# A change to a kernel

A Trainium2 kernel in Tile for eight cores. Each change is traced through the code before it is run; then its result is given, and at the end why.

## The inputs

From the reference program:

~~~python
D_MODEL = 1024
BATCH = 1
SEQ = 128
DEPTH = 1
DEC_BATCH = 1
DEC_SEQ = 512
PAST_LEN = 256
GRID_W = 64
POS_BASE = 10000.0
EPS = 1e-6
HG_HEADS = 4
HG_DK = 128
HG_DV = 128
HG_WIDTH = HG_HEADS * HG_DV
HG_CHUNK = 16
SG_GROUPS = 4
SG_WIDTH = 512
SG_GROUP_DIM = SG_WIDTH // SG_GROUPS
SG_CHUNK = 128
POOL_WINDOWS = (2, 4, 8, 16)
POOL_WIDTH = 512
POOL_GROUP_DIM = POOL_WIDTH // len(POOL_WINDOWS)
N_BRANCH = 3
IN_COLS = 5 * HG_WIDTH + 2 * SG_WIDTH + POOL_WIDTH + N_BRANCH * D_MODEL
D_FF = 2816
CONV_WIDTH = 3
N_MOD = 6
kernel_name = "hybrid_hgrn2_sgmlp_pool_diffusion_step"
_drawn_inputs = setup_float32
def setup_float32(seed: int = 0) -> dict:
    key = jax.random.key(0)
    ks = jax.random.split(key, 32)
    f32 = jnp.float32
    nrm = lambda k, shape, s: jax.random.normal(k, shape, f32) * s
    D = D_MODEL
    return {
        'x_prompt': nrm(ks[0], (BATCH, SEQ, D), 1.0),
        'x_sample': nrm(ks[1], (DEC_BATCH, DEC_SEQ, D), 1.0),
        'c': nrm(ks[2], (DEC_BATCH, D), 1.0),
        'state_hgrn': nrm(ks[3], (DEC_BATCH, DEPTH, 2, HG_HEADS, HG_DK, HG_DV), 0.5),
        'c_ctx': nrm(ks[4], (D,), 1.0),
        'norm_mix': 1.0 + nrm(ks[5], (DEPTH, D), 0.05),
        'norm_ffn': 1.0 + nrm(ks[6], (DEPTH, D), 0.05),
        'w_ada': nrm(ks[7], (DEPTH, D, N_MOD * D), 0.5 * D ** -0.5),
        'b_ada': nrm(ks[8], (DEPTH, N_MOD * D), 0.02),
        'w_in': nrm(ks[9], (DEPTH, D, IN_COLS), D ** -0.5),
        'lb_logits': nrm(ks[10], (DEPTH, 2, HG_WIDTH), 0.5),
        'hg_norm': 1.0 + nrm(ks[11], (DEPTH, HG_DV), 0.05),
        'w_branch_hg': nrm(ks[12], (DEPTH, HG_WIDTH, D), HG_WIDTH ** -0.5),
        'w_branch_sg': nrm(ks[13], (DEPTH, SG_WIDTH, D), SG_WIDTH ** -0.5),
        'w_branch_pool': nrm(ks[14], (DEPTH, POOL_WIDTH, D), POOL_WIDTH ** -0.5),
        'w_out': nrm(ks[15], (DEPTH, D, D), D ** -0.5),
        'sg_norm': 1.0 + nrm(ks[16], (DEPTH, SG_WIDTH), 0.05),
        'sg_w': nrm(ks[17], (DEPTH, SG_GROUPS, SG_CHUNK, SG_CHUNK), SG_CHUNK ** -0.5),
        'sg_b': 1.0 + nrm(ks[18], (DEPTH, SG_GROUPS, SG_CHUNK), 0.1),
        'pool_w': nrm(ks[19], (DEPTH, len(POOL_WINDOWS), POOL_GROUP_DIM, POOL_GROUP_DIM), POOL_GROUP_DIM ** -0.5),
        'pool_scale': 1.0 + nrm(ks[20], (DEPTH, POOL_WIDTH), 0.1),
        'ffn_up': nrm(ks[21], (DEPTH, D, 2 * D_FF), D ** -0.5),
        'ffn_conv_w': nrm(ks[22], (DEPTH, CONV_WIDTH, 2 * D_FF), CONV_WIDTH ** -0.5),
        'ffn_conv_b': nrm(ks[23], (DEPTH, 2 * D_FF), 0.02),
        'ffn_down': nrm(ks[24], (DEPTH, D_FF, D), D_FF ** -0.5),
        'final_norm': 1.0 + nrm(ks[25], (D,), 0.05),
    }
def setup_float32(seed=0):
    import zlib
    import numpy as np
    out = dict(_drawn_inputs(seed))
    spreads = {}
    factors = {'state_hgrn': 25.202,
     'norm_ffn': 4.078,
     'hg_norm': 8.0,
     'sg_norm': 8.0,
     'sg_b': 5.271,
     'pool_scale': 4.014,
     'ffn_conv_b': 8.0}
    for name, (base, spread) in spreads.items():
        noise = np.random.default_rng([zlib.crc32(name.encode()), seed]).standard_normal(out[name].shape)
        drawn = base * np.exp(spread * noise) if base else spread * noise
        out[name] = __import__('jax').numpy.asarray(drawn.astype(out[name].dtype))
    for name, factor in factors.items():
        out[name] = (out[name] * factor).astype(out[name].dtype)
    return out
def setup_inputs():
    return {k: jnp.asarray(v).astype(jnp.bfloat16) for k, v in setup_float32(0).items()}
~~~

## The kernel

This version passes the check below. Parts that the changes do not touch are left out, as marked.

~~~python
import numpy as np
import ml_dtypes
import concourse.bass as bass
from concourse import mybir
F32 = mybir.dt.float32
BF = mybir.dt.bfloat16
U16 = mybir.dt.uint16
I32 = mybir.dt.int32
AF = mybir.ActivationFunctionType
ALU = mybir.AluOpType
G8 = [list(range(8))]
D = 1024
EPS = 1e-6
NLEV = 7
def input_shard_spec():
    return {}
def _consts():
    bf = ml_dtypes.bfloat16
    t = np.arange(128)
    s_, t_ = np.meshgrid(t, t, indexing="ij")
    T = np.zeros((NLEV + 2, 128, 128), np.float32)
    M = np.zeros((6, 128, 32), np.uint16)
    for lv in range(NLEV):
        B = 128 >> lv
        m = (t_ // B) * B + B // 2 - 1
        right = (t_ % B) >= B // 2
        T[lv] = np.where(right, (s_ > m) & (s_ <= t_), (s_ > t_) & (s_ <= m))
    T[NLEV] = s_ <= t_
    T[NLEV + 1] = s_ > t_
    u, v = np.meshgrid(np.arange(32), np.arange(32), indexing="ij")
    for n, B in enumerate((32, 16, 8, 4, 2)):
        M[n] = np.tile((u // B == v // B) & (u % B < B // 2) & (v % B >= B // 2), (4, 1))
    M[5] = np.tile(u == v, (4, 1))
# ... lines 34 to 42 left out
    for c in range(8):
        d, w = c % 2, (2, 4, 8, 16)[c // 2]
        def full(n):
            a = np.zeros((n, n), np.float32)
            for q in range(n):
                lo, hi = max(q - w // 2, 0), min(q + w // 2, n)
                a[lo:hi, q] = 1.0 / (hi - lo)
                a[q, q] -= 1.0
            return a
# ... lines 52 to 62 left out
def kernel(tc, ins, outs):
# ... lines 64 to 68 left out
    sp = nc.sync.partition_id()
# ... lines 70 to 72 left out
    V, A, P, T = nc.vector, nc.scalar, nc.gpsimd, nc.tensor
    NT, NM = (NLEV + 2) * 128, 6 * 32
    SET6 = "natural_log_exp_and_others"
    def dep(a, b, sync=False):
        tc.add_manual_dep(a.ins, b.ins.name, mybir.DependencyInfo(
            mybir.DependencyClass.Sync if sync else mybir.DependencyClass.NoSync, mybir.DependencyReason.DATA),
            reason="order")
    last = {}
    def load(out, in_, after=None, eng=None):
        eng = eng or nc.sync
        i = eng.dma_start(out=out, in_=in_)
        if id(eng) in last:
            dep(i, last[id(eng)])
        last[id(eng)] = i
        if after is not None:
            dep(i, after, True)
        return i
    import contextlib
    st = contextlib.ExitStack()
    with st:
        cp = st.enter_context(tc.sbuf_pool(name="const", bufs=1))
        wp = st.enter_context(tc.sbuf_pool(name="wts", bufs=1))
        wk = st.enter_context(tc.sbuf_pool(name="work", bufs=1))
# ... lines 96 to 99 left out
        xo = p0.tile([80, D], BF, name="xo")
        pos_t = p0.tile([80, D], BF, name="pos_t")
        rowsA = cp.tile([16, 128], BF, name="rowsA")
        idt = cp.tile([128, 128], BF, name="idt")
# ... lines 104 to 112 left out
        wada_v = ins["w_ada"][0].rearrange("(k p) c -> p k c", p=128)
        wadaA = wb.tile([128, 8, 256], BF, name="wadaA")
        load(wadaA[:], wada_v[:, :, bass.ds(sp * 256, 256)])
        badaA = cp.tile([1, 256], BF, name="badaA")
        load(badaA[:], ins["b_ada"][:, bass.ds(sp * 256, 256)])
        rows = cp.tile([64, 128], BF, name="rows")
        RO = {}
# ... lines 120 to 126 left out
        NR = r0
        win = ins["w_in"][0].rearrange("(k p) c -> p k c", p=128)
        wf = wb.tile([128, 8, 128], BF, name="wf")
        wq = wb.tile([128, 8, 128], BF, name="wq")
        wi = wb.tile([128, 8, 320], BF, name="wi")
        wg = wb.tile([128, 8, 512], BF, name="wg")
# ... lines 133 to 135 left out
        CA = cp.tile([128, NT + NM + 128 + 768], U16, name="CA")
# ... lines 137 to 142 left out
        ones = cp.tile([128, 128], BF, name="ones")
        V.memset(ones[:], 1.0)
        eps = cp.tile([128, 1], F32, name="eps")
        V.memset(eps[:], EPS)
        def gather(src, dst, pat="R p f -> S p R f"):
            with tc.collective(replica_groups=G8, shared_outs=[dst], sems=1) as cc:
                inc = cc.remote_dma_broadcast_einops(dst, src, remote_sem=cc.sems[0], repeat=pat)
                cc.wait_inc(cc.sems[0], inc, acquire=[dst])
        def a2a(src, dst, pat="R p S f -> S p R f"):
            with tc.collective(replica_groups=G8, shared_outs=[dst], sems=1) as cc:
                inc = cc.remote_dma_broadcast_einops(dst, src, remote_sem=cc.sems[0], rearrange=pat)
                cc.wait_inc(cc.sems[0], inc, acquire=[dst])
        def bc(ap, n):
            return ap.unsqueeze(2).to_broadcast([ap.shape[0], ap.shape[1], n])
        vec = cp.tile([128, 64], F32, name="vec")
        hT_own = None
        xT = wk.tile([128, 8, 80], F32, name="xT")
        hT = wk.tile([128, 8, 640], BF, name="hT", tag="hT")
        cw = cp.tile([128, 6, 4], F32, name="cw")
        wsT = cp.tile([128, 128], BF, name="wsT")
        bcol = cp.tile([128, 1], F32, name="bcol")
        modA = wk.tile([128, 2, 8, 2], F32, name="modA")
        modB = wk.tile([128, 4, 8, 2], F32, name="modB")
        sc = wk.tile([128, 8, 2], BF, name="sc")
        A1 = wk.tile([128, 8, 2], F32, name="A1")
        xf = wk.tile([80, D], BF, name="xf")
        xgr = [p0.tile([128, 8, 328 - 8 * h], BF, name=f"xg{h}") for h in range(2)]
        xgs = [t[:, :, 0:320].rearrange("p r (k t) -> p r k t", k=4) for t in xgr]
        xhTs = [wk.tile([128, 328 - 8 * h], BF, name=f"xhT{h}") for h in range(2)]
        with tc.psum_pool(name="ps0", bufs=1) as ps0:
            pr = ps0.tile([128, 16], BF, name="pr")
            wt0 = ps0.tile([128, 512], F32, name="wt0")
            T.matmul(wt0[:, 0:64], lhsT=ones[:], rhs=ones[:, bass.ds(tpid % 2 * 64, 64)], start=True, stop=True)
            T.transpose(pr[:], rowsA[:], idt[:16, :16])
            vc = wk.tile([128, 16], F32, name="vc")
            ivc = V.tensor_copy(vc[:], pr[:])
            ec = wk.tile([128, 16], F32, name="ec")
# ... lines 180 to 188 left out
            sq = p0.tile([80, D], BF, name="sq")
            ss = wk.tile([80, 1], F32, name="ss")
# ... lines 191 to 194 left out
            xh = p0.tile([80, D], BF, name="xh")
            pm = ps0.tile([128, 2, 2], F32, name="pm")
# ... lines 197 to 203 left out
            for h in range(2):
                V.tensor_scalar(xh[:, h * 512:h * 512 + 512], xf[:, h * 512:h * 512 + 512], ss[:], None, op0=ALU.mult)
                px = ps0.tile([128, 4, 80], BF, name=f"px{h}")
# ... lines 207 to 210 left out
            pv = ps0.tile([128, 64], BF, name="pv")
# ... lines 212 to 233 left out
            s0 = cp.tile([128, 128], BF, name="s0")
# ... lines 235 to 240 left out
            wadaB = wb.tile([128, 8, 512], BF, name="wadaB")
            sgw = cp.tile([128, 128], BF, name="sgw")
            load(sgw[:], ins["sg_w"][0][bass.ds(hs, 1), :, :].rearrange("a t s -> t (a s)"))
            rows2 = cp.tile([1, 128], BF, name="rows2")
            load(rows2[:], ins["sg_b"][0][bass.ds(hs, 1), :])
            vgain = cp.tile([128, 64], BF, name="vgain")
            load(vgain[:], ins["sg_norm"][0][bass.ds(sp * 64, 64)].partition_broadcast(128))
            crows = cp.tile([4, 704], BF, name="crows")
# ... lines 249 to 255 left out
        o_snd = wk.tile([128, 8, 80], BF, name="o_snd")
        o_rcv = wk.tile([128, 8, 80], BF, name="o_rcv")
        sg_snd = wk.tile([64, 8, 80], BF, name="sg_snd")
        sg_rcv = wk.tile([64, 8, 80], BF, name="sg_rcv")
        pz_snd = wk.tile([128, 8, 128], BF, name="pz_snd")
        pz_rcv = wk.tile([128, 8, 128], BF, name="pz_rcv")
        P.memset(pz_snd[64:128, :, 48:128], 0.0)
        g_snd = wk.tile([128, 3, 8, 80], BF, name="g_snd")
        thg = wk.tile([128, 3, 8, 80], BF, name="thg")
        hgate = wk.tile([128, 4, 80], F32, name="hgate")
        merged = wk.tile([128, 8, 80], BF, name="merged")
        A2 = wk.tile([128, 8, 2], F32, name="A2")
        wsg = wb.tile([64, 8, D], BF, name="wsg")
        wpl = wb.tile([64, 8, 128], BF, name="wpl")
        wbp = wb.tile([128, 4, D], BF, name="wbp")
        wbh = wb.tile([128, 4, D], BF, name="wbh")
        wo = wb.tile([128, 8, D], BF, name="wo")
        wu = wp.tile([128, 8, 2, 352], BF, name="wu")
        wd = wp.tile([128, 3, D], BF, name="wd")
        with tc.psum_pool(name="psX", bufs=1) as psX, tc.psum_pool(name="psB", bufs=2) as psB:
            zf = psX.tile([128, 5, 128], F32, name="zf", tag="x")
            zqs = psB.tile([128, 512], F32, name="zqs", tag="w")
            zqp = psB.tile([128, 128], F32, name="zqp", tag="w")
# ... lines 279 to 290 left out
            eq = p2.tile([128, 640], F32, name="eq")
# ... lines 292 to 294 left out
            e = p2.tile([128, 5, 128], F32, name="e")
# ... lines 296 to 299 left out
            L = p2.tile([128, 5, 128], F32, name="L")
            A.activation(L[:], e[:], AF.Ln, bias=1.0)
            Lb = p2.tile([128, 5, 128], BF, name="Lb")
            iLb = V.tensor_copy(Lb[:], L[:])
            f = p2.tile([128, 5, 128], F32, name="f")
            A.activation(f[:], L[:], AF.Exp, scale=-1.0)
            ktok = p2.tile([128, 5, 128], BF, name="ktok")
            V.tensor_tensor(ktok[:], e[:], f[:], op=ALU.mult)
            A.activation(eq[:], eq[:], AF.Exp, scale=-1.0)
            PM = p2.tile([128, 2, 640], BF, name="PM")
            q1 = vp % 2
            def slot(e_, lo, hi):
                return PM[:, bass.ds(e_, 1), lo:hi].rearrange("p a t -> p (a t)")
            for src, lo, hi in ((zqs, 0, 512), (zqp, 512, 640)):
                V.scalar_tensor_tensor(slot(1 - q1, lo, hi), src[:], float(128 ** -0.5), eq[:, lo:hi], op0=ALU.mult, op1=ALU.mult)
            pk = psB.tile([128, 5, 128], BF, name="pk", tag="w")
# ... lines 316 to 318 left out
            Eall = p2.tile([128, NLEV + 1, 640], BF, name="Eall")
            Ev = []
            for l0, l1 in ((0, 4), (4, 8)):
                Dp = psB.tile([128, 4, 128], F32, name="Dp", tag="d")
# ... lines 323 to 328 left out
            Wc = p2.tile([128, 5, 32], BF, name="Wc")
            V.memset(Wc[:], 0.0)
            def blocks(dst, g0, g1):
                for j in range(5):
                    for b in range(4):
                        c0 = j * 128 + b * 32
                        T.matmul(dst[b * 32:b * 32 + 32, j, :], lhsT=g0[:, c0:c0 + 32], rhs=g1[:, c0:c0 + 32], start=True, stop=True)
            X = psX.tile([128, 5, 128], F32, name="X", tag="x")
            for lv in range(NLEV):
                B = 128 >> lv
                Dp = psB.tile([128, 4, 128], F32, name="Dp", tag="d")
                for j in range(4):
                    T.matmul(Dp[:, j, :], lhsT=Lb[:, j, :], rhs=Tt[:, lv, :], start=True, stop=True)
                E = Eall[:, lv, :]
# ... lines 343 to 353 left out
                else:
                    W = psB.tile([128, 5, 32], F32, name="W", tag="w")
                    blocks(W, Gt, Gt)
                    V.copy_predicated(Wc[:], Mt[:, lv - 2, :].unsqueeze(1).to_broadcast([128, 5, 32]), W[:])
                if lv == 1:
                    Dp = psB.tile([128, 4, 128], F32, name="Dp", tag="d")
                    for j in range(4):
                        T.matmul(Dp[:, j, :], lhsT=Tt[:, NLEV + 1, :], rhs=Lb[:, j, :], start=True, stop=True)
                    kend = p2.tile([128, 5, 128], BF, name="kend")
                    A.activation(Eall[:, NLEV, 0:512], Dp[:].rearrange("p j t -> p (j t)"), AF.Exp, scale=-1.0)
                    V.tensor_tensor(kend[:].rearrange("p j t -> p (j t)"), Eall[:, NLEV, :], ktok[:].rearrange("p j t -> p (j t)"), op=ALU.mult)
                    pdc = psB.tile([128, 5, 2], F32, name="pdc", tag="w")
                    for j in range(5):
                        T.matmul(pdc[:, j, :], lhsT=Lb[:, j, :], rhs=ones[:, 0:2], start=True, stop=True)
                    dec = p2.tile([128, 10], F32, name="dec")
                    A.activation(dec[:], pdc[:].rearrange("p j s -> p (j s)"), AF.Exp, scale=-1.0)
                if lv == 4:
                    Dp = psB.tile([128, 4, 128], F32, name="Dp", tag="d")
                    for j in range(4):
                        T.matmul(Dp[:, j, :], lhsT=Lb[:, j, :], rhs=Tt[:, NLEV, :], start=True, stop=True)
                    qpre = p2.tile([128, 4, 128], BF, name="qpre")
                    A.activation(qpre[:], Dp[:], AF.Exp, scale=-1.0)
                    V.tensor_tensor(qpre[:].rearrange("p j t -> p (j t)"), qpre[:].rearrange("p j t -> p (j t)"), slot(1 - q1, 0, 512), op=ALU.mult)
                if lv == 2:
                    W = psB.tile([128, 5, 32], F32, name="W", tag="w")
                    blocks(W, PM[:, 0, :], PM[:, 1, :])
                    V.copy_predicated(Wc[:], Mt[:, 5, :].unsqueeze(1).to_broadcast([128, 5, 32]), W[:])
                    Ssb = p2.tile([128, 5, 128], BF, name="Ssb")
# ... lines 382 to 393 left out
            itok = p2.tile([128, 5, 128], BF, name="itok")
            ztok = p2.tile([128, 5, 192], BF, name="ztok")
            for j0, j1 in ((0, 4), (4, 5)):
                zi = psB.tile([128, 4, 128], F32, name="zi", tag="f")
# ... lines 398 to 401 left out
            for j0, j1 in ((0, 2), (2, 4), (4, 5)):
                zi = psB.tile([128, 2, 192], F32, name="zu", tag="f")
# ... lines 404 to 407 left out
            U = psB.tile([128, 4, 128], F32, name="U", tag="d")
            for j in range(4):
                T.matmul(U[:, j, :], lhsT=kend[:, j, :], rhs=itok[:, j, :], start=True, stop=True)
            Up = psB.tile([128, 128], F32, name="Up", tag="w")
            iU = T.matmul(Up[:], lhsT=kend[:, 4, :], rhs=itok[:, 4, :], start=True, stop=True)
            Sall = p2.tile([128, 4, 128], F32, name="Sall")
            tp = [q1 * 3, q1 + 1, 2 - q1, q1 * (-3) + 3]
            def dsl(t, e_):
                return t[:, bass.ds(e_, 1), :].rearrange("p a v -> p (a v)")
            i_ = V.tensor_copy(dsl(Sall, tp[0]), s0[:])
# ... lines 418 to 421 left out
            Sb = p2.tile([128, 4, 128], BF, name="Sb")
            V.tensor_copy(Sb[:], Sall[:])
            oT = psX.tile([128, 5, 128], F32, name="oT", tag="x")
# ... lines 425 to 429 left out
            sfin = wk.tile([128, 128], BF, name="sfin")
            V.tensor_copy(sfin[:], Up[:])
            uv = p2.tile([128, 5, 128], BF, name="uv")
# ... lines 433 to 435 left out
            vsq = p2.tile([128, 5, 64], F32, name="vsq")
            V.tensor_tensor(vsq[:], uv[:, :, 64:128], uv[:, :, 64:128], op=ALU.mult)
            vss = p2.tile([128, 5], F32, name="vss")
            ivss = V.tensor_reduce(vss[:], vsq[:], axis=mybir.AxisListType.X, op=ALU.add)
            vssa = p2.tile([128, 8, 5], F32, name="vssa")
            gather(vss[:], vssa[:])
            a2a(o_snd[:], o_rcv[:])
            pws = psB.tile([128, 128], BF, name="pws", tag="w")
            T.transpose(pws[:], sgw[:], idt[:])
            V.tensor_copy(wsT[:], pws[:])
            pb = psB.tile([128, 2], F32, name="pb", tag="w")
            T.matmul(pb[:], lhsT=rows2[:], rhs=ones[0:1, 0:2], start=True, stop=True)
            V.tensor_copy(bcol[:], pb[:, 0:1])
            ppl = psX.tile([64, 5, 128], F32, name="ppl", tag="x")
# ... lines 450 to 458 left out
            px2 = psB.tile([128, 8, 80], BF, name="px2", tag="w")
# ... lines 460 to 465 left out
            zg_ = psB.tile([128, 384], F32, name="zg_", tag="f")
# ... lines 467 to 470 left out
            tg = p2.tile([128, 384], F32, name="tg")
# ... lines 472 to 477 left out
            osum = wk.tile([128, 4, 80], F32, name="osum")
            ov = o_rcv[:].rearrange("p (h e) t -> p h e t", e=2)
            iosum = V.tensor_tensor(osum[:], ov[:, :, 0, :], ov[:, :, 1, :], op=ALU.add)
            osq = p2.tile([128, 4, 80], BF, name="osq")
            iosq = V.tensor_tensor(osq[:], osum[:], osum[:], op=ALU.mult)
            def spatial():
                vr = p2.tile([128, 5], F32, name="vr")
                sp_o["vr"] = V.tensor_reduce(vr[:], vssa[:].rearrange("p r j -> p j r"), axis=mybir.AxisListType.X, op=ALU.add)
                va = p2.tile([128, 5], F32, name="va")
                vb = p2.tile([128, 5], F32, name="vb")
# ... lines 488 to 493 left out
                    sp_o["nw"] = V.scalar_tensor_tensor(va[:], vb[:], 1.5, va[:], op0=ALU.add, op1=ALU.mult)
                vr = va
                vn = p2.tile([128, 5, 64], BF, name="vn")
# ... lines 497 to 499 left out
                pmx = psB.tile([128, 320], F32, name="pmx", tag="w")
                sp_o["pmx"] = T.matmul(pmx[:], lhsT=wsT[:], rhs=vn[:].rearrange("p j c -> p (j c)"), start=True, stop=True)
                osg = p2.tile([128, 5, 64], BF, name="osg")
                V.scalar_tensor_tensor(osg[:], pmx[:].rearrange("p (j c) -> p j c", j=5), bcol[:], uv[:, :, 0:64], op0=ALU.add, op1=ALU.mult)
                psg = psB.tile([64, 5, 128], BF, name="psg", tag="w")
# ... lines 505 to 507 left out
                sp_o["sg"] = V.tensor_copy(sg_snd[:].rearrange("p r (j i) -> p j r i", j=5), psg[:].rearrange("p j (r i) -> p j r i", r=8))
            spatial()
            ors = wk.tile([128, 320], F32, name="ors")
            hgh = wk.tile([128, 1], F32, name="hgh")
# ... lines 512 to 514 left out
            og = wk.tile([128, 4, 80], F32, name="og")
            for a, b, c_ in ((0, 32, zr[:, :, 0, 0:32]), (32, 64, zr[:, :, 1, 0:32]), (64, 80, zr[:, :, 0, 32:48])):
                V.scalar_tensor_tensor(og[:, :, a:b], c_, hg_, osum[:, :, a:b], op0=ALU.mult, op1=ALU.mult)
            pp1 = psB.tile([128, 4, 80], F32, name="pp1", tag="w")
# ... lines 519 to 522 left out
            pss = psB.tile([128, 320], F32, name="pss", tag="w")
            ipss = T.matmul(pss[:], lhsT=ones[:], rhs=osq[:].rearrange("p h t -> p (h t)"), start=True, stop=True)
            dep(ipss, ipp)
            pool_o = wk.tile([128, 4, 80], BF, name="pool_o")
            ipool = V.tensor_tensor(pool_o[:], pp1[:], bc(vec[:, RO["psc"]:RO["psc"] + 4], 80), op=ALU.mult)
            gsig, g3 = [], {}
            for n_, m in enumerate((2, 0, 1)):
                zs = psB.tile([128, 512], F32, name="zs", tag="d")
                zp = psB.tile([128, 128], F32, name="zp", tag="f")
# ... lines 532 to 543 left out
                a2a(g_snd[:, m], thg[:, m])
            dep(sp_o["pmx"], g3[4])
            dep(sp_o["psg0"], g3[7])
            dep(sp_o["pp0"], sp_o["psg"])
            pre6 = A.preload_act_table_set(SET6)
            for i_ in gsig:
                dep(pre6, i_)
            i_ = A.activation(ors[:], pss[:], AF.Ln, scale=1.0 / 128, bias=eps[:])
            dep(i_, pre6)
            iors = A.activation(ors[:], ors[:], AF.Exp, scale=-0.5)
            on = wk.tile([128, 4, 80], BF, name="on")
            ion = V.tensor_tensor(on[:].rearrange("p h t -> p (h t)"), og[:].rearrange("p h t -> p (h t)"), ors[:], op=ALU.mult)
            badaB = cp.tile([1, 512], BF, name="badaB")
            load(badaB[:], ins["b_ada"][:, bass.ds(sp * 512 + 2048, 512)])
            for q in range(2):
                load(wadaB[:, q * 4:q * 4 + 4, :], wada_v[:, q * 4:q * 4 + 4, bass.ds(sp * 512 + 2048, 512)], after=(iuv, ippl)[q])
            for q in range(4):
                load(wo[:, :, q * 256:q * 256 + 256], wov[:, :, q * 256:q * 256 + 256], after=gsig[3 + 2 * q]) if q < 2 else None
# ... lines 562 to 564 left out
        GW = ((0, 33), (32, 80))
        x1c = [wk.tile([128, 8, hi - lo], F32, name=f"x1{n}") for n, (lo, hi) in enumerate(GW)]
        h2c = [wk.tile([128, 8, hi - lo], BF, name=f"h2o{n}") for n, (lo, hi) in enumerate(GW)]
        h2g = [wk.tile([128, 8, 8, hi - lo], BF, name=f"h2g{n}") for n, (lo, hi) in enumerate(GW)]
        with tc.psum_pool(name="psC", bufs=2, reuse_waits="tile") as psC:
            macc = p3.tile([128, 2, 320], BF, name="macc")
            pe_b = [None]
            def branch(gi, kt, lhs, rhs):
                pb_ = psC.tile([128, 2, 512], F32, name="pb_", tag="big", bufs=3)
                for b in range(2):
                    for m in range(4):
                        for k in range(kt):
                            M_ = b * 4 + m
                            pe_b[0] = T.matmul(pb_[:, b, m * 80:(m + 1) * 80], lhsT=lhs(k, M_), rhs=rhs(k), start=k == 0, stop=k == kt - 1)
                th = thg[:, gi].rearrange("p (b m) t -> p b (m t)", b=2)
                return pb_[:, :, 0:320], th
            pmB = psC.tile([128, 4, 2], F32, name="pmB", tag="s")
            for m in range(4):
                for k in range(8):
                    T.matmul(pmB[:, m, :], lhsT=wadaB[:, k, m * 128:m * 128 + 128], rhs=sc[:, k, :], start=k == 0, stop=False)
                ipm = T.matmul(pmB[:, m, :], lhsT=badaB[:, m * 128:m * 128 + 128], rhs=ones[0:1, 0:2], start=False, stop=True)
            modB_own = wk.tile([128, 8], F32, name="modB_own")
            imb = V.tensor_copy(modB_own[:], pmB[:].rearrange("p m s -> p (m s)"))
            gather(modB_own[:], modB[:].rearrange("p t (r f) s -> p (t r) (f s)", r=2))
            mt = p3.tile([128, 2, 320], BF, name="mt")
            pbp, th = branch(2, 4, lambda k, m: wbp[:, k, m * 128:(m + 1) * 128], lambda k: pool_o[:, k, :])
            paces = [V.scalar_tensor_tensor(macc[:], th, 1.0, pbp, op0=ALU.add, op1=ALU.mult)]
            pbh, th = branch(0, 4, lambda k, m: wbh[:, k, m * 128:(m + 1) * 128], lambda k: on[:, k, :])
            paces.append(V.scalar_tensor_tensor(mt[:], th, 1.0, pbh, op0=ALU.add, op1=ALU.mult))
            for q in (2, 3):
                load(wo[:, :, q * 256:q * 256 + 256], wov[:, :, q * 256:q * 256 + 256], after=paces[q - 2])
            V.tensor_tensor(macc[:], macc[:], mt[:], op=ALU.add)
            pbs, th = branch(1, 8, lambda k, m: wsg[:, k, m * 128:(m + 1) * 128], lambda k: sg_rcv[:, k, :])
            mg = merged[:].rearrange("p (b m) t -> p b (m t)", b=2)
            for b in range(2):
# ... lines 600 to 604 left out
            for q in range(2):
                for a in range(2):
                    load(wu[:, q * 4:q * 4 + 4, a, :], wuv[:, q * 4:q * 4 + 4, a, bass.ds(sp * 352, 352)], after=imrg)
            V.tensor_scalar(modB[:, 0], modB[:, 0], 0.5, None, op0=ALU.mult)
            V.scalar_tensor_tensor(A2[:], modB[:, 2], 1.0, bc(vec[:, RO["nffn"]:RO["nffn"] + 8], 2), op0=ALU.add, op1=ALU.mult)
            pc = psC.tile([128, 6, 4], BF, name="pc", tag="s")
            for a in range(2):
                for m in range(3):
                    w = 128 if m < 2 else 96
                    i_ = T.transpose(pc[:w, a * 3 + m, :], crows[:, a * 352 + m * 128:a * 352 + m * 128 + w], idt[:4, :4])
                    dep(i_, pe_b[0])
            for a in range(2):
                A.activation(cw[:, a * 3:a * 3 + 2, :], pc[:, a * 3:a * 3 + 2, :], AF.Copy)
                A.activation(cw[:96, a * 3 + 2, :], pc[:96, a * 3 + 2, :], AF.Copy)
            wt1 = psC.tile([128, 2, 512], F32, name="wt1", tag="big", bufs=3)
            for _ in range(3):
                i_ = T.matmul(wt1[:, 0, :], lhsT=idt[:], rhs=wbp[:, 0, 0:512], start=True, stop=True)
                dep(i_, pe_b[0])
                wlast = i_
            xadd, laststat = [], None
            po = [psC.tile([128, 4, 80], F32, name=f"po{b}", tag="s") for b in range(2)]
            for kh in range(2):
                for M_ in range(8):
                    for k in range(kh * 4, kh * 4 + 4):
                        i_ = T.matmul(po[M_ // 4][:, M_ % 4, :], lhsT=wo[:, k, M_ * 128:(M_ + 1) * 128],
                                      rhs=merged[:, k, :], start=k == 0 and M_ % 4 == 0, stop=k == 7 and M_ % 4 == 3)
                        dep(i_, wlast)
                        wlast = i_
            for n, (lo, hi) in enumerate(GW):
                x1, h2o, w = x1c[n], h2c[n], hi - lo
                parts = [(lo, min(hi, 64), 1)] + ([(64, hi, 0)] if hi > 64 else [])
                sq_ = p3.tile([128, 8, w], BF, name=f"sqa{n}")
                xn = p3.tile([128, 8, w], F32, name=f"xn{n}")
# ... lines 638 to 650 left out
                p_ = psC.tile([128, w], F32, name=f"pa{n}", tag="big", bufs=3)
# ... lines 652 to 661 left out
                r_ = p3.tile([128, w], F32, name=f"ra{n}")
# ... lines 663 to 669 left out
        sall = wk.tile([128, 8, 128], BF, name="sall")
# ... lines 671 to 674 left out
        UW, UL = (257, 259, 129), (256, 258, 128)
        CW = (32, 32, 16)
        h2n = [lt.tile([128, 8, UW[n]], BF, name=f"h2n{n}") for n in range(3)]
        P.memset(h2n[1][:, :, 130:131], 0.0)
        first, nats = {}, {}
        def natural(n):
            ga = h2g[0][:].rearrange("p r k t -> p k r t")
            gb = h2g[1][:].rearrange("p r k t -> p k r t")
# ... lines 683 to 697 left out
        xhi = [lt.tile([128, 8, w], BF, name=f"xhi{n}") for n, w in enumerate(CW)]
        xlo = [lt.tile([128, 8, w], BF, name=f"xlo{n}") for n, w in enumerate(CW)]
# ... lines 700 to 708 left out
        acts = [[lt.tile([128, UL[n]], BF, name=f"act{n}{m}") for m in range(3)] for n in range(3)]
        y_snd = [lt.tile([128, 8, 8, w], BF, name=f"ysnd{n}") for n, w in enumerate(CW)]
        y_rcv = [lt.tile([128, 8, 8, w], BF, name=f"yrcv{n}") for n, w in enumerate(CW)]
        fos = [lt.tile([w, D], BF, name=f"fo{n}") for n, w in enumerate(CW)]
        falls = [lt.tile([w, 8, D], BF, name=f"fall{n}") for n, w in enumerate(CW)]
        with tc.psum_pool(name="psD", bufs=2, reuse_waits="tile") as psD:
            pe_prev = [None]
            def pe(i):
                dep(i, pe_prev[0])
                pe_prev[0] = i
                return i
            cvs, us, cvi = {}, {}, {}
            def up(n, ma=((0, 0), (0, 1), (1, 0), (1, 1), (2, 0), (2, 1)), conv_=True):
                for m, a in ma:
                    w = 128 if m < 2 else 96
                    U = psD.tile([128, UW[n]], F32, name="U", tag=f"u{a}")
                    for k in range(8):
                        lw = wu[:, k, a, m * 128:m * 128 + w]
                        if n == 0 and m == 0 and a == 0:
                            ga = h2g[0][:, :, k, :]
                            pe(T.matmul(U[:w, 0:256].rearrange("p (j r i) -> p j r i", j=2, r=8), lhsT=lw,
                                          rhs=ga[:, :, 0:32].rearrange("p r (j i) -> p j r i", j=2),
                                          start=k == 0, stop=False))
                            pe(T.matmul(U[:w, 256:257], lhsT=lw, rhs=ga[:, 0, 32:33], start=False, stop=k == 7))
                        else:
                            pe(T.matmul(U[:w, :], lhsT=lw, rhs=h2n[n][:, k, :], start=k == 0, stop=k == 7))
                    us[n, m, a] = U
                if conv_:
                    conv(n, ma)
            def conv(n, ma):
                L_ = UL[n]
                for m, a in ma:
                    w = 128 if m < 2 else 96
                    U = us[n, m, a]
                    ci = a * 3 + m
                    cv = lt.tile([128, L_], F32, name=f"cv{a}{n}", bufs=2)
                    cb = lt.tile([128, L_], BF if a else F32, name=f"cb{a}{n}", bufs=2)
                    w0, w1, w2 = (cw[:w, ci, x:x + 1] for x in range(3))
                    c_ = 0 if n == 0 else 1
                    cvi[n, m, a] = A.activation(cv[:w, :], U[:w, c_:c_ + L_], AF.Identity, bias=cw[:w, ci, 3:4], scale=w1)
                    convs.append(cvi[n, m, a])
                    if n == 0:
                        i_ = V.scalar_tensor_tensor(cv[:w, 1:L_], U[:w, 0:L_ - 1], w0, cv[:w, 1:L_], op0=ALU.mult, op1=ALU.add)
                        V.scalar_tensor_tensor(cb[:w, :], U[:w, 1:L_ + 1], w2, cv[:w, :], op0=ALU.mult, op1=ALU.add)
                    else:
                        i_ = V.scalar_tensor_tensor(cv[:w, 0:L_ - 1], U[:w, 2:L_ + 1], w2, cv[:w, 0:L_ - 1], op0=ALU.mult, op1=ALU.add)
                        V.scalar_tensor_tensor(cb[:w, :], U[:w, 0:L_], w0, cv[:w, :], op0=ALU.mult, op1=ALU.add)
                    first[n, m, a] = i_
                    cvs[a] = cb
                    if a == 0:
                        continue
                    sl = lt.tile([128, L_], BF, name=f"sl{n}", bufs=2)
                    silus.append(A.activation(sl[:w, :], cvs[0][:w, :], AF.Silu))
                    dep(silus[-1], pre18)
                    V.tensor_tensor(acts[n][m][:w, :], sl[:w, :], cvs[1][:w, :], op=ALU.mult)
            def down(n):
                for M_ in range(8):
                    y = psD.tile([128, 256], F32, name="y", tag="y", bufs=4)
                    for k in range(3):
                        w = 128 if k < 2 else 96
                        lw = wd[:w, k, M_ * 128:(M_ + 1) * 128]
                        if n == 1:
                            a_ = acts[1][k][:w, :]
                            rhs = bass.AP(a_.tensor, a_.offset, [list(a_.ap[0]), [130, 2], [1, 128]])
                            pe(T.matmul(y[:].rearrange("p (b t) -> p b t", b=2), lhsT=lw, rhs=rhs, start=k == 0, stop=k == 2))
                        else:
                            pe(T.matmul(y[:], lhsT=lw, rhs=acts[n][k][:w, :], start=k == 0, stop=k == 2))
                    for jn, (j0, j1, s) in enumerate(((0, 2, 1),) if n == 0 else ((0, 1, 1), (1, 2, 0))):
                        g = modB[:, 3, M_, s:s + 1]
                        o_ = y_snd[n][:, :, M_, j0 * 16:j1 * 16].rearrange("p r (j i) -> p j r i", i=16)
                        i_ = y[:, j0 * 128:j1 * 128].rearrange("p (j r i) -> p j r i", r=8, i=16)
                        if (M_ + jn) % 2:
                            evac[n, 1, M_] = A.activation(o_, i_, AF.Copy, scale=g)
                        else:
                            evac[n, 0, M_] = i_ = V.tensor_scalar(o_, i_, g, None, op0=ALU.mult)
                            if n == 1 and M_ == 2:
                                first["d1"] = i_
                a2a(y_snd[n][:].rearrange("p r m t -> p r (m t)"), y_rcv[n][:].rearrange("p r m t -> p r (m t)"))
            def down_last(k0, k1):
                for k in range(k0, k1):
                    w = 128 if k < 2 else 96
                    for M_ in range(8):
                        pe(T.matmul(yl[M_ // 4][:, M_ % 4, :], lhsT=wd[:w, k, M_ * 128:(M_ + 1) * 128], rhs=acts[2][k][:w, :],
                                    start=k == 0 and M_ % 4 == 0, stop=k == 2 and M_ % 4 == 3))
                if k1 == 3:
                    for M_ in range(4, 8):
                        ievl = A.activation(y_snd[2][:, :, M_, :], yl[1][:, M_ - 4, :].rearrange("p (r i) -> p r i", r=8), AF.Copy, scale=modB[:, 3, M_, 1:2])
                    evac[2] = V.tensor_tensor(y_snd[2][:, :, 0:4, :].rearrange("p r m i -> p m r i"),
                                              yl[0][:].rearrange("p m (r i) -> p m r i", r=8),
                                              modB[:, 3, 0:4, 1:2].unsqueeze(3).to_broadcast([128, 4, 8, 16]), op=ALU.mult)
                    dep(first["sq1"], ievl)
                    a2a(y_snd[2][:].rearrange("p r m t -> p r (m t)"), y_rcv[2][:].rearrange("p r m t -> p r (m t)"))
            def total(n):
                y2 = psD.tile([128, 8, CW[n]], F32, name=f"y2{n}", tag="y", bufs=4)
                y2f = y2[:].rearrange("p m t -> p (m t)")
                pe(T.matmul(y2f, lhsT=idt[:], rhs=xhi[n][:].rearrange("p m t -> p (m t)"), start=True, stop=False))
                pe(T.matmul(y2f, lhsT=idt[:], rhs=xlo[n][:].rearrange("p m t -> p (m t)"), start=False, stop=False))
                for r in range(8):
                    pe(T.matmul(y2f, lhsT=idt[:], rhs=y_rcv[n][:, r].rearrange("p m t -> p (m t)"), start=False, stop=r == 7))
                return y2
            o1 = outs[1][0].rearrange("(j r i) d -> j i r d", j=4, r=8)
            fx = {}
            def start(n):
                w = CW[n]
                x2 = total(n)
                xb2 = lt.tile([128, 8, w], BF, name=f"xb2{n}")
                i_ = V.tensor_tensor(xb2[:], x2[:], bc(vec[:, RO["fin"]:RO["fin"] + 8], w), op=ALU.mult)
                if n == 0:
                    first["x20"] = i_
                sq_ = lt.tile([128, 8, w], BF, name=f"sqf{n}")
                first[f"sq{n}"] = A.activation(sq_[:], x2[:], AF.Square)
                fx[n] = (sq_, xb2)
            def final(n):
                w = CW[n]
                sq_, xb2 = fx[n]
                p_ = psD.tile([w, 1], F32, name=f"pq{n}", tag="y", bufs=4)
                for k in range(8):
                    pe(T.matmul(p_[:], lhsT=sq_[:, k, :], rhs=ones[:, 0:1], start=k == 0, stop=k == 7))
                if n < 2:
                    pf = psD.tile([w, D], BF, name=f"pf{n}", tag=("y", "u0")[n], bufs=(4, 2)[n])
                    pfs = (pf[:, 0:512], pf[:, 512:1024])
                else:
                    pfs = [psD.tile([w, 512], BF, name=f"pf2{h}", tag=f"u{h}")[:] for h in range(2)]
                for k in range(8):
                    pe(T.transpose(pfs[k // 4][:, (k % 4) * 128:(k % 4) * 128 + 128], xb2[:, k, :], idt[:]))
                r3 = lt.tile([w, 1], F32, name=f"r3{n}")
                if n == 0:
                    va = lt.tile([w, 1], F32, name="va3")
                    vb = lt.tile([w, 1], F32, name="vb3")
                    V.tensor_scalar(r3[:], p_[:], 1.0 / D, EPS, op0=ALU.mult, op1=ALU.add)
                    V.tensor_scalar(va[:].bitcast(I32), r3[:].bitcast(I32), 1, None, op0=ALU.arith_shift_right)
                    P.tensor_scalar(va[:].bitcast(I32), va[:].bitcast(I32), -1, 0x5F3759DF, op0=ALU.mult, op1=ALU.add)
                    for _ in range(2):
                        P.tensor_tensor(vb[:], va[:], va[:], op=ALU.mult)
                        P.tensor_tensor(vb[:], vb[:], r3[:], op=ALU.mult)
                        P.tensor_scalar(vb[:], vb[:], -0.5, 1.5, op0=ALU.mult, op1=ALU.add)
                        P.tensor_tensor(va[:], va[:], vb[:], op=ALU.mult)
                    r3 = va
                else:
                    i_ = A.activation(r3[:], p_[:], AF.Ln, scale=1.0 / D, bias=eps[:w])
                    dep(i_, pre6)
                    A.activation(r3[:], r3[:], AF.Exp, scale=-0.5)
                if n == 0:
                    ifo = A.activation(fos[n][:], pf[:], AF.Copy, scale=r3[:])
                elif n == 1:
                    V.tensor_scalar(fos[n][:], pf[:], r3[:], None, op0=ALU.mult)
                else:
                    A.activation(fos[n][:, 0:512], pfs[0], AF.Copy, scale=r3[:])
                    V.tensor_scalar(fos[n][:, 512:1024], pfs[1], r3[:], None, op0=ALU.mult)
                gather(fos[n][:], falls[n][:])
                if n == 0:
                    for j in range(2):
                        nc.sync.dma_start(out=o1[j], in_=falls[0][j * 16:j * 16 + 16, :, :])
                elif n == 1:
                    nc.sync.dma_start(out=o1[2], in_=falls[1][0:16, :, :])
                    nc.scalar.dma_start(out=outs[0][0].rearrange("(r i) d -> i r d", r=8), in_=falls[1][16:32, :, :])
                else:
                    nc.sync.dma_start(out=o1[3], in_=falls[2][:, :, :])
                return ifo if n == 0 else None
            silus, convs, evac = [], [], {}
            pre18 = A.preload_act_table_set("silu_and_others")
            dep(pre18, lastexp)
            wtile = psD.tile([128, 512], F32, name="wtile", tag="y", bufs=4)
            for _ in range(2):
                warm = T.matmul(wtile[:], lhsT=idt[:], rhs=wu[:, 0].rearrange("p a c -> p (a c)")[:, 0:512], start=True, stop=True)
                dep(warm, laststat)
                pe_prev[0] = warm
# ... lines 876 to 879 left out
            load(wd[:, 0:2, :], ins["ffn_down"][0][bass.ds(sp * 352, 256), :].rearrange("(k p) d -> p k d", p=128), after=convs[0])
            load(wd[0:96, 2, :], ins["ffn_down"][0][bass.ds(sp * 352 + 256, 96), :])
            for e_ in range(2):
                load(outs[2][0, 0, e_].rearrange("h k v -> k h v"), sall[:].rearrange("k (h e) v -> k e h v", e=2)[:, e_])
            up(1, ((0, 0), (0, 1), (1, 0)), False)
            conv(1, ((0, 0),))
            down(0)
            conv(1, ((0, 1), (1, 0)))
            dep(cvi[1, 0, 1], evac[0, 1, 5])
            dep(first[1, 0, 1], evac[0, 0, 6])
            up(1, ((1, 1), (2, 0), (2, 1)))
            start(0)
            up(2, ((0, 0), (0, 1)), False)
            down(1)
            ifo0 = final(0)
            conv(2, ((0, 0), (0, 1)))
            dep(cvi[2, 0, 0], evac[1, 1, 4])
            dep(first[2, 0, 0], evac[1, 0, 4])
            up(2, ((1, 0), (1, 1), (2, 0), (2, 1)))
            dep(ifo0, convs[-1])
# ... lines 900 to 903 left out
            yl = [psD.tile([128, 4, 128], F32, name=f"yl{b}", tag=f"u{b}") for b in range(2)]
            down_last(0, 3)
            wt2 = psD.tile([128, 256], F32, name="wt2", tag="y", bufs=4)
            final(1)
            for _ in range(6):
                pe(T.matmul(wt2[:], lhsT=idt[:], rhs=wu[:, 0].rearrange("p a c -> p (a c)")[:, 0:256], start=True, stop=True))
            start(2)
            final(2)
            for q in ((0, 0, 1), (0, 1, 0), (0, 1, 1), (0, 2, 0)):
                dep(first[q], nats[1])
            dep(first["d1"], first["x20"])
~~~

## The check

Each version is built for the chip and then run in the instruction-level simulator with its race detector on. The run must end, and the outputs must be finite and agree with the reference within bounds. A version can fail by a data race, a semaphore race, a deadlock, NaN or inf, wrong values, a read of memory that it has not written, or a refusal by the build. The simulator fills memory that was never written with NaN and refuses most reads of bytes that still belong to an earlier tile. Tile gives a tile its slot at its first write; tiles of one tag take their slots in the order in which the code first writes them, while other ready work may be reordered; a deadlock over slots is found when the kernel is built. The race detector takes semaphore waits and drains, with what follows from them, as order. Queue order serves between TensorE's matmuls and transposes, except in the row-tile case below; on another engine it does not order a compute instruction's write after an earlier compute instruction's read, whatever the distance. It also counts as data races, when nothing orders them, two engines on one PSUM bank and 32-partition quadrant, reads included; two matmuls from different row tiles of one tiling mode into one bank and quadrant; and two Pool instructions in which different Q7 cores both read or both write the same 16 partitions, the cores being counted from each operand's start partition. A wait on an engine's compute instruction covers its earlier compute instructions. Most reads of SBUF or PSUM bytes last written under another tensor's name are refused, padding included.

## Change 1, to the kernel above

~~~diff
--- before.py
+++ after.py
@@ -555,10 +555,12 @@
             ion = V.tensor_tensor(on[:].rearrange("p h t -> p (h t)"), og[:].rearrange("p h t -> p (h t)"), ors[:], op=ALU.mult)
             badaB = cp.tile([1, 512], BF, name="badaB")
             load(badaB[:], ins["b_ada"][:, bass.ds(sp * 512 + 2048, 512)])
-            for q in range(2):
-                load(wadaB[:, q * 4:q * 4 + 4, :], wada_v[:, q * 4:q * 4 + 4, bass.ds(sp * 512 + 2048, 512)], after=(iuv, ippl)[q])
             for q in range(4):
-                load(wo[:, :, q * 256:q * 256 + 256], wov[:, :, q * 256:q * 256 + 256], after=gsig[3 + 2 * q]) if q < 2 else None
+                load(wadaB[:, q * 2:q * 2 + 2, :], wada_v[:, q * 2:q * 2 + 2, bass.ds(sp * 512 + 2048, 512)], after=(iuv, iuv, ippl, sp_o["nw"])[q])
+            for q in range(4):
+                load(wo[:, 0:4, q * 256:q * 256 + 256], wov[:, 0:4, q * 256:q * 256 + 256], after=(gsig[3], gsig[5], sp_o["sg"], iors)[q])
+            for q in range(4):
+                load(wo[:, 4:8, q * 256:q * 256 + 256], wov[:, 4:8, q * 256:q * 256 + 256], after=ion)
         s2.close()
         s3 = contextlib.ExitStack()
         p3 = s3.enter_context(tc.sbuf_pool(name="p3", bufs=1, reuse_waits="tile"))
@@ -578,21 +580,11 @@
                             pe_b[0] = T.matmul(pb_[:, b, m * 80:(m + 1) * 80], lhsT=lhs(k, M_), rhs=rhs(k), start=k == 0, stop=k == kt - 1)
                 th = thg[:, gi].rearrange("p (b m) t -> p b (m t)", b=2)
                 return pb_[:, :, 0:320], th
-            pmB = psC.tile([128, 4, 2], F32, name="pmB", tag="s")
-            for m in range(4):
-                for k in range(8):
-                    T.matmul(pmB[:, m, :], lhsT=wadaB[:, k, m * 128:m * 128 + 128], rhs=sc[:, k, :], start=k == 0, stop=False)
-                ipm = T.matmul(pmB[:, m, :], lhsT=badaB[:, m * 128:m * 128 + 128], rhs=ones[0:1, 0:2], start=False, stop=True)
-            modB_own = wk.tile([128, 8], F32, name="modB_own")
-            imb = V.tensor_copy(modB_own[:], pmB[:].rearrange("p m s -> p (m s)"))
-            gather(modB_own[:], modB[:].rearrange("p t (r f) s -> p (t r) (f s)", r=2))
             mt = p3.tile([128, 2, 320], BF, name="mt")
             pbp, th = branch(2, 4, lambda k, m: wbp[:, k, m * 128:(m + 1) * 128], lambda k: pool_o[:, k, :])
             paces = [V.scalar_tensor_tensor(macc[:], th, 1.0, pbp, op0=ALU.add, op1=ALU.mult)]
             pbh, th = branch(0, 4, lambda k, m: wbh[:, k, m * 128:(m + 1) * 128], lambda k: on[:, k, :])
             paces.append(V.scalar_tensor_tensor(mt[:], th, 1.0, pbh, op0=ALU.add, op1=ALU.mult))
-            for q in (2, 3):
-                load(wo[:, :, q * 256:q * 256 + 256], wov[:, :, q * 256:q * 256 + 256], after=paces[q - 2])
             V.tensor_tensor(macc[:], macc[:], mt[:], op=ALU.add)
             pbs, th = branch(1, 8, lambda k, m: wsg[:, k, m * 128:(m + 1) * 128], lambda k: sg_rcv[:, k, :])
             mg = merged[:].rearrange("p (b m) t -> p b (m t)", b=2)
@@ -607,6 +599,15 @@
                     load(wu[:, q * 4:q * 4 + 4, a, :], wuv[:, q * 4:q * 4 + 4, a, bass.ds(sp * 352, 352)], after=imrg)
             V.tensor_scalar(modB[:, 0], modB[:, 0], 0.5, None, op0=ALU.mult)
             V.scalar_tensor_tensor(A2[:], modB[:, 2], 1.0, bc(vec[:, RO["nffn"]:RO["nffn"] + 8], 2), op0=ALU.add, op1=ALU.mult)
+            pmB = psC.tile([128, 4, 2], F32, name="pmB", tag="s")
+            for m in range(4):
+                for k in range(8):
+                    i_ = T.matmul(pmB[:, m, :], lhsT=wadaB[:, k, m * 128:m * 128 + 128], rhs=sc[:, k, :], start=k == 0, stop=False)
+                    dep(i_, pe_b[0])
+                ipm = T.matmul(pmB[:, m, :], lhsT=badaB[:, m * 128:m * 128 + 128], rhs=ones[0:1, 0:2], start=False, stop=True)
+            modB_own = wk.tile([128, 8], F32, name="modB_own")
+            imb = V.tensor_copy(modB_own[:], pmB[:].rearrange("p m s -> p (m s)"))
+            gather(modB_own[:], modB[:].rearrange("p t (r f) s -> p (t r) (f s)", r=2))
             pc = psC.tile([128, 6, 4], BF, name="pc", tag="s")
             for a in range(2):
                 for m in range(3):
@@ -617,9 +618,9 @@
                 A.activation(cw[:, a * 3:a * 3 + 2, :], pc[:, a * 3:a * 3 + 2, :], AF.Copy)
                 A.activation(cw[:96, a * 3 + 2, :], pc[:96, a * 3 + 2, :], AF.Copy)
             wt1 = psC.tile([128, 2, 512], F32, name="wt1", tag="big", bufs=3)
-            for _ in range(3):
+            for _ in range(1):
                 i_ = T.matmul(wt1[:, 0, :], lhsT=idt[:], rhs=wbp[:, 0, 0:512], start=True, stop=True)
-                dep(i_, pe_b[0])
+                dep(i_, ipm)
                 wlast = i_
             xadd, laststat = [], None
             po = [psC.tile([128, 4, 80], F32, name=f"po{b}", tag="s") for b in range(2)]
@@ -761,7 +762,7 @@
                     silus.append(A.activation(sl[:w, :], cvs[0][:w, :], AF.Silu))
                     dep(silus[-1], pre18)
                     V.tensor_tensor(acts[n][m][:w, :], sl[:w, :], cvs[1][:w, :], op=ALU.mult)
-            def down(n):
+            def down(n, mid=None):
                 for M_ in range(8):
                     y = psD.tile([128, 256], F32, name="y", tag="y", bufs=4)
                     for k in range(3):
@@ -781,22 +782,25 @@
                             evac[n, 1, M_] = A.activation(o_, i_, AF.Copy, scale=g)
                         else:
                             evac[n, 0, M_] = i_ = V.tensor_scalar(o_, i_, g, None, op0=ALU.mult)
-                            if n == 1 and M_ == 2:
-                                first["d1"] = i_
+                    if mid is not None and M_ == 2:
+                        mid()
                 a2a(y_snd[n][:].rearrange("p r m t -> p r (m t)"), y_rcv[n][:].rearrange("p r m t -> p r (m t)"))
             def down_last(k0, k1):
                 for k in range(k0, k1):
                     w = 128 if k < 2 else 96
                     for M_ in range(8):
-                        pe(T.matmul(yl[M_ // 4][:, M_ % 4, :], lhsT=wd[:w, k, M_ * 128:(M_ + 1) * 128], rhs=acts[2][k][:w, :],
-                                    start=k == 0 and M_ % 4 == 0, stop=k == 2 and M_ % 4 == 3))
+                        pe(T.matmul(yl[YB[M_]][:, M_ - YO[YB[M_]], :], lhsT=wd[:w, k, M_ * 128:(M_ + 1) * 128], rhs=acts[2][k][:w, :],
+                                    start=k == 0 and M_ in YO, stop=k == 2 and M_ in (3, 4, 7)))
                 if k1 == 3:
-                    for M_ in range(4, 8):
-                        ievl = A.activation(y_snd[2][:, :, M_, :], yl[1][:, M_ - 4, :].rearrange("p (r i) -> p r i", r=8), AF.Copy, scale=modB[:, 3, M_, 1:2])
+                    for M_ in range(5, 8):
+                        ievl = A.activation(y_snd[2][:, :, M_, :], yl[2][:, M_ - 5, :].rearrange("p (r i) -> p r i", r=8), AF.Copy, scale=modB[:, 3, M_, 1:2])
                     evac[2] = V.tensor_tensor(y_snd[2][:, :, 0:4, :].rearrange("p r m i -> p m r i"),
                                               yl[0][:].rearrange("p m (r i) -> p m r i", r=8),
                                               modB[:, 3, 0:4, 1:2].unsqueeze(3).to_broadcast([128, 4, 8, 16]), op=ALU.mult)
+                    V.tensor_scalar(y_snd[2][:, :, 4, :], yl[1][:, 0, :].rearrange("p (r i) -> p r i", r=8), modB[:, 3, 4, 1:2], None, op0=ALU.mult)
+                    evac["l"] = ievl
                     dep(first["sq1"], ievl)
+                    dep(first["xb1"], evac[2])
                     a2a(y_snd[2][:].rearrange("p r m t -> p r (m t)"), y_rcv[2][:].rearrange("p r m t -> p r (m t)"))
             def total(n):
                 y2 = psD.tile([128, 8, CW[n]], F32, name=f"y2{n}", tag="y", bufs=4)
@@ -813,8 +817,7 @@
                 x2 = total(n)
                 xb2 = lt.tile([128, 8, w], BF, name=f"xb2{n}")
                 i_ = V.tensor_tensor(xb2[:], x2[:], bc(vec[:, RO["fin"]:RO["fin"] + 8], w), op=ALU.mult)
-                if n == 0:
-                    first["x20"] = i_
+                first["x20" if n == 0 else f"xb{n}"] = i_
                 sq_ = lt.tile([128, 8, w], BF, name=f"sqf{n}")
                 first[f"sq{n}"] = A.activation(sq_[:], x2[:], AF.Square)
                 fx[n] = (sq_, xb2)
@@ -849,22 +852,22 @@
                     dep(i_, pre6)
                     A.activation(r3[:], r3[:], AF.Exp, scale=-0.5)
                 if n == 0:
-                    ifo = A.activation(fos[n][:], pf[:], AF.Copy, scale=r3[:])
+                    for h in range(2):
+                        A.activation(fos[n][:, h * 512:h * 512 + 512], pfs[h], AF.Copy, scale=r3[:])
                 elif n == 1:
                     V.tensor_scalar(fos[n][:], pf[:], r3[:], None, op0=ALU.mult)
                 else:
                     A.activation(fos[n][:, 0:512], pfs[0], AF.Copy, scale=r3[:])
                     V.tensor_scalar(fos[n][:, 512:1024], pfs[1], r3[:], None, op0=ALU.mult)
+            def send(n):
                 gather(fos[n][:], falls[n][:])
                 if n == 0:
-                    for j in range(2):
-                        nc.sync.dma_start(out=o1[j], in_=falls[0][j * 16:j * 16 + 16, :, :])
+                    pass
                 elif n == 1:
                     nc.sync.dma_start(out=o1[2], in_=falls[1][0:16, :, :])
                     nc.scalar.dma_start(out=outs[0][0].rearrange("(r i) d -> i r d", r=8), in_=falls[1][16:32, :, :])
                 else:
                     nc.sync.dma_start(out=o1[3], in_=falls[2][:, :, :])
-                return ifo if n == 0 else None
             silus, convs, evac = [], [], {}
             pre18 = A.preload_act_table_set("silu_and_others")
             dep(pre18, lastexp)
@@ -890,25 +893,30 @@
             up(1, ((1, 1), (2, 0), (2, 1)))
             start(0)
             up(2, ((0, 0), (0, 1)), False)
-            down(1)
-            ifo0 = final(0)
+            down(1, lambda: final(0))
+            send(0)
             conv(2, ((0, 0), (0, 1)))
             dep(cvi[2, 0, 0], evac[1, 1, 4])
             dep(first[2, 0, 0], evac[1, 0, 4])
             up(2, ((1, 0), (1, 1), (2, 0), (2, 1)))
-            dep(ifo0, convs[-1])
             start(1)
             pre6 = A.preload_act_table_set(SET6)
             for i_ in silus:
                 dep(pre6, i_)
-            yl = [psD.tile([128, 4, 128], F32, name=f"yl{b}", tag=f"u{b}") for b in range(2)]
+            yl = [psD.tile([128, 4, 128], F32, name=f"yl{b}", tag=f"u{b % 2}") for b in range(3)]
+            YO, YB = (0, 4, 5), (0, 0, 0, 0, 1, 2, 2, 2)
             down_last(0, 3)
+            for j in range(2):
+                i_ = nc.sync.dma_start(out=o1[j], in_=falls[0][j * 16:j * 16 + 16, :, :])
+                dep(i_, evac["l"], True)
             wt2 = psD.tile([128, 256], F32, name="wt2", tag="y", bufs=4)
             final(1)
-            for _ in range(6):
+            send(1)
+            for _ in range(2):
                 pe(T.matmul(wt2[:], lhsT=idt[:], rhs=wu[:, 0].rearrange("p a c -> p (a c)")[:, 0:256], start=True, stop=True))
             start(2)
             final(2)
+            send(2)
             for q in ((0, 0, 1), (0, 1, 0), (0, 1, 1), (0, 2, 0)):
                 dep(first[q], nats[1])
-            dep(first["d1"], first["x20"])
+            dep(evac[1, 0, 2], first["x20"])
~~~

### Trace

1. The hunks, in order.
 - wadaB load: two pieces of four k rows become four pieces of two, gated on iuv, iuv, ippl and `sp_o["nw"]`.
 - wo load: eight pieces in two k halves, gated on gsig[3], gsig[5], `sp_o["sg"]`, iors and ion. The two paces-gated loads go.
 - The pmB block (16 KiB PSUM pool psC, tag "s"), with `modB_own` and the gather into `modB`, leaves its place before the branches.
 - The block returns after the `modB[:, 0]` scaling and the `A2` line, with NoSync edges to pe_b.
 - wt1: one warm matmul instead of three, after ipm.
 - `down(n, mid=None)`: calls mid after M_ == 2; `first["d1"]` goes.
 - down_last: `yl` becomes three tiles (tags u0, u1, u0) through YO and YB; new edges on `first["xb1"]`, and `evac["l"]`.
 - start: records `first["xb{n}"]`.
 - final and send are split; n == 0 evacuates in two ACT halves; the o1[0:2] DMAs come after down_last.
 - Main sequence: calls reordered, warm matmuls 6 to 2, last edge put on `evac[1, 0, 2]`.

2. wadaB pieces: q = 0 covers k 0:2, q = 1 covers 2:4, q = 2 covers 4:6, q = 3 covers 6:8, so all 8 rows are covered. The consumer `lhsT=wadaB[:, k, m * 128:m * 128 + 128]` comes later in the code, so Tile adds the waits. Names: `sp_o["nw"]` is set in `spatial()`, called above. Nothing is left unloaded.

3. wo pieces: k 0:4 times four column quarters, then k 4:8 times four, which is 8 × 1024 columns in full. `ion` and `iors` are assigned just above the loads; `gsig[5]` was already used as `gsig[3 + 2 * q]` at q = 1. The first reader is po, later. The removed paces loads carried only their own pacing waits, and nothing else used them.

4. Moved pmB block: who writes `modB` before its first read? In the old order `gather(modB_own[:], modB[:]...)` comes before the branches, and after them stand
`V.tensor_scalar(modB[:, 0], modB[:, 0], 0.5, None, op0=ALU.mult)` and
`V.scalar_tensor_tensor(A2[:], modB[:, 2], 1.0, bc(...), ...)`.
The diff keeps both as context lines above the added pmB lines. In the new order the scaling reads modB[:, 0], A2 reads modB[:, 2], and only then come pmB, `modB_own` and the gather.

5. Could Tile move the gather ahead of the two reads? Tile derives dependencies from the order in which the code records accesses. For these reads no earlier write is recorded, so there is no read-after-write edge. The later gather gets a write-after-read edge on both, and a write-after-write edge on the scaling, so the gather must follow them. The order is fixed the wrong way round on every schedule.

6. Could other bytes of modB have been written earlier? `modB = wk.tile([128, 4, 8, 2], F32)` holds four modulation vectors of 1024 for two conditions. The gather delivers 8 ranks × 4 column blocks × 128 = 4096 = 4 × 1024, which is the whole tile, so this is its intended producer. `modA` holds the other two vectors. wk has bufs=1 and modB has its own tag. No printed line before the scaling writes modB. Lines 600 to 604 are left out, between the merged loop and the wu loads; in the passing code they follow the same gather and are unchanged, and nothing printed gives them a reason to fill modB.

7. What the reads then meet: modB[:, 2] is read with no write at all to it, so A2 is computed from never-written bytes, which the simulator fills with NaN. modB[:, 0] is read equally unwritten. After that the gather overwrites modB[:, 0] with unhalved values, and A2 is not recomputed in any printed line. Even with harmless bytes the 0.5 factor would be lost and the FFN scale would be wrong. The fault is a read before the producer.

8. The rest of the moved block: tag "s" has two slots, with first writes in the order pmB, pc, po0, po1. pc takes the second slot, po0 waits for `imb`, and po1 waits for the cw copies. wt1 waits on ipm by NoSync on the same engine. These do not cycle.

9. `mid` in down(1): tag y has four slots. y20 takes one and M_ = 0, 1, 2 the other three; pq0 reuses the slot of y20 once xb20 and sq0 have read it, and pf0 that of M_ = 0 once evacuated. M_ = 3 and 4 can follow on the slots of M_ = 1 and 2, M_ = 5 on that of pq0, and M_ = 6 at worst waits for the two ACT copies of fos[0]. Those depend on the Pool Newton chain, which needs only p_ and not any later y. `evac[1, 0, 2]` exists, since M_ = 2 with jn = 0 is even. `pfs` is set for n < 2. No cycle appears.

10. yl: YB maps M_ 0–3 to tile 0, 4 to tile 1 and 5–7 to tile 2; column M_ − YO[YB] gives 0..3, 0, 0..2, inside 4. Each tile is 2 KiB, one bank. The start flag falls once per bank at k = 0, M_ in (0, 4, 5), which fits the bank-wide clear of the written bits that the Trainium skill's PSUM page describes; later columns overwrite on clear bits. ACT reads tile 2, while DVE reads tiles 0 and 1, so the engines use separate banks. u0 and u1 have two slots each, and pf1 and pf2 follow after these are read. `first["xb1"]` and `first["sq1"]` are set in start(1), before down_last.

11. Output split: falls[0] is gathered in `send(0)`, and the o1[0:2] DMAs come later in the code with a Sync edge on `evac["l"]`, set at k1 == 3. Tile waits for the gather before the DMA reads. All rows are still stored.

12. Weighing: the yl, y ring and load changes close on their lines. The moved gather does not: modB[:, 0] and modB[:, 2] are consumed before anything writes them, on every schedule. NaN in A2 and wrong values downstream would be consequences; the read of unwritten memory comes first. Forecast: the version fails at that read.

Verdict before the run: it reads memory that it has not written, or goes out of bounds (chance of passing: 3 in 100).

### Result

The version read memory that it had not written, or went out of bounds.

~~~text
concourse.bass_interp.WorkerFailure: Worker process crashed during simulation: 1 (exit code 1), 2 (exit code 1), 3 (exit code 1), 4 (exit code 1), 5 (exit code 1), 6 (exit code 1), 7 (exit code 1), 8 (exit code 1)
Worker 1 raised RuntimeError: Attempt to read data for sbuf tensor modB_158 (id: 27) accessed memory that's uninitialized
(The other workers' errors are in this exception's `raised`, and on stderr.)
~~~

## Trying a fix

Step 7 of the trace found this fault: the uninitialized sbuf tensor modB_158 that worker 1 reports is modB, read by the 0.5 scaling and `A2` ahead of its moved gather. The repair must record both reads after that gather; moving them keeps the later modulation matmuls.

~~~diff
--- before.py
+++ after.py
@@ -598,6 +598,4 @@
                 for a in range(2):
                     load(wu[:, q * 4:q * 4 + 4, a, :], wuv[:, q * 4:q * 4 + 4, a, bass.ds(sp * 352, 352)], after=imrg)
-            V.tensor_scalar(modB[:, 0], modB[:, 0], 0.5, None, op0=ALU.mult)
-            V.scalar_tensor_tensor(A2[:], modB[:, 2], 1.0, bc(vec[:, RO["nffn"]:RO["nffn"] + 8], 2), op0=ALU.add, op1=ALU.mult)
             pmB = psC.tile([128, 4, 2], F32, name="pmB", tag="s")
             for m in range(4):
@@ -609,4 +607,6 @@
             imb = V.tensor_copy(modB_own[:], pmB[:].rearrange("p m s -> p (m s)"))
             gather(modB_own[:], modB[:].rearrange("p t (r f) s -> p (t r) (f s)", r=2))
+            V.tensor_scalar(modB[:, 0], modB[:, 0], 0.5, None, op0=ALU.mult)
+            V.scalar_tensor_tensor(A2[:], modB[:, 2], 1.0, bc(vec[:, RO["nffn"]:RO["nffn"] + 8], 2), op0=ALU.add, op1=ALU.mult)
             pc = psC.tile([128, 6, 4], BF, name="pc", tag="s")
             for a in range(2):
~~~

Both reads now follow the gather, so they wait for its count, and the halved values are no longer overwritten. Each core's send takes its data from `imb` and has neither moved line ahead of it, so no cross-core cycle arises, and no tile or byte is added. The remaining risk is a fault hidden so far: a read of modB in the left-out merged lines, or another fault of the run in the reordered tail. The printed lines show none, so a pass is likely. Chance of passing: 85 in 100.

The patched version passed the check.

The run confirms that with both lines behind the gather the check finds no further fault, including in the left-out lines and the tail that the forecast had named as risks; the patched version was not run on a chip. The patch cures the fault and adds no order beyond what the data needs. It gives up no part of the change: the modulation matmuls stay after the branches. No other printed place needs mending.

## Why change 1 failed

The rule is that a VectorE instruction's read of bytes never written is refused; that a version can fail by such a read comes from the check's text. Tile orders accesses as the code records them, and a gather's `acquire=[dst]` holds only this core's later accesses. Before the change the gather stood above the branches, so the 0.5 scaling and `A2` were later accesses and waited for its count.

A chip would be harmed too (not run): `A2` would come from stale SBUF, and the gather would later overwrite `modB[:, 0]` unhalved. The code settles this.

The trace in hindsight. The forecast before the first run was right, by the true cause. Steps 4 and 5 decided it: both reads are recorded ahead of the only printed producer, the gather. Step 6's arithmetic holds: 8 × 4 × 128 = 4096 = 4 × 1024.

The 16 KiB that step 1 gives for the pool psC holds per partition: three "big" slots of two banks and two "s" slots of one make 8 banks of 2 KiB. `pmB` itself is 4 × 2 × 4 = 32 bytes per partition, in one bank.

Step 6 leans on a guess about lines 600 to 604, and step 7 speaks of printed lines only. The message settles that bytes of `modB` were still unwritten when they were read. The passing run of the patched version settles for the checker the slot questions of steps 8 to 10.

To carry over. When a block that produces a buffer is moved later, list every read and write of the buffer between the old and new places; Tile orders them as the code records them, and a collective's acquire holds only accesses written after it.
